# Schedule of the woven projections in the expert loop: order of late first-tile queries and gate blocks, weight stream order, and tick positions of the later phases and the tile-1 search

A Trainium2 kernel in raw Bass, reviewed for correctness before it was run.

## The reference

~~~python
import math
import jax, jax.numpy as jnp
from jax import lax
import numpy as np
D_MODEL = 1024
BATCH = 1
SEQ = 512
DEPTH = 1
DEC_BATCH = 8
DEC_SEQ = 1
PAST_LEN = 2048
PAGE_SIZE = 128
N_Q_HEADS = 8
N_KV_HEADS = 2
Q_PER_KV = N_Q_HEADS // N_KV_HEADS
HEAD_DIM = 64
WINDOW = 128
Q_BLOCK = 128
N_BUCKETS = 32
MAX_DISTANCE = 128
N_DELTA_HEADS = 4
DK = 128
DV = 128
CONV_W = 4
CHUNK = 64
N_KEYS = 128
N_EXPERTS = N_KEYS * N_KEYS
PEER_HEADS = 8
PEER_KEY_DIM = 256
PEER_HALF = PEER_KEY_DIM // 2
PEER_TOPK = 16
PEER_BLOCK = 256
RMS_EPS = 1e-6
N_ADA = 6
ATTN_Q_W = N_Q_HEADS * HEAD_DIM
ATTN_KV_W = N_KV_HEADS * HEAD_DIM
DELTA_QK_W = N_DELTA_HEADS * DK
DELTA_V_W = N_DELTA_HEADS * DV
CONV_DIM = 2 * DELTA_QK_W + DELTA_V_W
IN_WIDTHS = (ATTN_Q_W, ATTN_KV_W, ATTN_KV_W, CONV_DIM, N_DELTA_HEADS, N_DELTA_HEADS, DELTA_V_W, D_MODEL, D_MODEL)
IN_W = sum(IN_WIDTHS)
kernel_name = 'hybrid_swa_gdn_peer_step'
def _split(x, widths):
    points, acc = [], 0
    for w in widths[:-1]:
        acc += w
        points.append(acc)
    return jnp.split(x, points, axis=-1)
def _rmsnorm(x, g):
    xf = x.astype(jnp.float32)
    y = xf * lax.rsqrt(jnp.mean(xf * xf, axis=-1, keepdims=True) + RMS_EPS)
    return (y * g.astype(jnp.float32)).astype(x.dtype)
def _l2norm(x):
    return x * lax.rsqrt(jnp.sum(x * x, axis=-1, keepdims=True) + RMS_EPS)
def _rel_bucket(dist):
    n = jnp.maximum(dist, 0)
    max_exact = N_BUCKETS // 2
    nf = jnp.maximum(n, 1).astype(jnp.float32)
    large = max_exact + (jnp.log(nf / max_exact) / math.log(MAX_DISTANCE / max_exact)
                         * (N_BUCKETS - max_exact)).astype(jnp.int32)
    return jnp.where(n < max_exact, n, jnp.minimum(large, N_BUCKETS - 1))
def _swa_attend(q, k, v, q_pos, k_pos, sinks, rel_bias):
    nb, nq = q_pos.shape
    nk = k_pos.shape[1]
    dist = q_pos[:, :, None] - k_pos[:, None, :]
    valid = (dist >= 0) & (dist < WINDOW) & (k_pos[:, None, :] >= 0)
    bias = rel_bias.astype(jnp.float32)[_rel_bucket(dist)]
    bias = bias.reshape(nb, nq, nk, N_KV_HEADS, Q_PER_KV).transpose(0, 3, 4, 1, 2)
    logits = jnp.einsum('bnqhgd,bnkhd->bnhgqk', q.astype(jnp.float32), k.astype(jnp.float32)) * (HEAD_DIM ** -0.5)
    logits = jnp.where(valid[None, :, None, None], logits + bias[None], -jnp.inf)
    sink = sinks.astype(jnp.float32).reshape(N_KV_HEADS, Q_PER_KV)[None, None, :, :, None, None]
    m = jnp.maximum(jnp.max(logits, axis=-1, keepdims=True), sink)
    p = jnp.exp(logits - m)
    denom = jnp.sum(p, axis=-1, keepdims=True) + jnp.exp(sink - m)
    o = jnp.einsum('bnhgqk,bnkhd->bnqhgd', p / denom, v.astype(jnp.float32))
    return o.astype(q.dtype)
def _swa_prompt(q, k, v, sinks, rel_bias):
    B, L = q.shape[:2]
    nb = L // Q_BLOCK
    qb = q.reshape(B, nb, Q_BLOCK, N_KV_HEADS, Q_PER_KV, HEAD_DIM)
    def band(t):
        tp = jnp.concatenate([jnp.zeros((B, Q_BLOCK, N_KV_HEADS, HEAD_DIM), t.dtype), t], axis=1)
        prev = tp[:, :L].reshape(B, nb, Q_BLOCK, N_KV_HEADS, HEAD_DIM)
        cur = t.reshape(B, nb, Q_BLOCK, N_KV_HEADS, HEAD_DIM)
        return jnp.concatenate([prev, cur], axis=2)
    blk = jnp.arange(nb, dtype=jnp.int32)[:, None]
    q_pos = blk * Q_BLOCK + jnp.arange(Q_BLOCK, dtype=jnp.int32)[None]
    k_pos = (blk - 1) * Q_BLOCK + jnp.arange(2 * Q_BLOCK, dtype=jnp.int32)[None]
    o = _swa_attend(qb, band(k), band(v), q_pos, k_pos, sinks, rel_bias)
    return o.reshape(B, L, N_KV_HEADS, Q_PER_KV, HEAD_DIM)
def _swa_sample(q, k, v, k_buf, v_buf, sinks, rel_bias):
    T = q.shape[1]
    W = k_buf.shape[1]
    kc = jnp.concatenate([k_buf.astype(k.dtype), k], axis=1)
    vc = jnp.concatenate([v_buf.astype(v.dtype), v], axis=1)
    q_pos = PAST_LEN + jnp.arange(T, dtype=jnp.int32)
    k_pos = PAST_LEN - W + jnp.arange(W + T, dtype=jnp.int32)
    o = _swa_attend(q[:, None], kc[:, None], vc[:, None], q_pos[None], k_pos[None], sinks, rel_bias)[:, 0]
    return o, kc[:, -W:], vc[:, -W:]
def _short_conv(u, buf, w):
    L = u.shape[1]
    full = jnp.concatenate([buf.astype(u.dtype), u], axis=1)
    out = full[:, 0:L] * w[0]
    for i in range(1, CONV_W):
        out = out + full[:, i:i + L] * w[i]
    return jax.nn.silu(out), full[:, L:]
def _gated_delta(q, k, v, g, beta, s0):
    B, L, H, _ = q.shape
    C = min(CHUNK, L)
    n = -(-L // C)
    pad = n * C - L
    q = _l2norm(q) * (DK ** -0.5)
    k = _l2norm(k)
    if pad:
        pw = ((0, 0), (0, pad), (0, 0), (0, 0))
        q, k, v = jnp.pad(q, pw), jnp.pad(k, pw), jnp.pad(v, pw)
        g, beta = jnp.pad(g, pw[:3]), jnp.pad(beta, pw[:3])
    def chunks(t):
        t = t.reshape((B, n, C, H) + t.shape[3:])
        return jnp.moveaxis(t, (1, 3), (0, 2))
    qc, kc, vc, bc = chunks(q), chunks(k), chunks(v), chunks(beta)
    gc = jnp.cumsum(chunks(g), axis=-1)
    causal = jnp.tril(jnp.ones((C, C), bool))
    strict = jnp.tril(jnp.ones((C, C), bool), -1)
    diff = gc[..., :, None] - gc[..., None, :]
    decay = jnp.where(causal, jnp.exp(jnp.where(causal, diff, 0.0)), 0.0)
    kb = kc * bc[..., None]
    vb = vc * bc[..., None]
    lmat = jnp.where(strict, jnp.einsum('nbhcd,nbhsd->nbhcs', kb, kc) * decay, 0.0)
    eye = jnp.eye(C, dtype=jnp.float32)
    tmat = lax.linalg.triangular_solve(lmat + eye, jnp.broadcast_to(eye, lmat.shape),
                                       left_side=True, lower=True, unit_diagonal=True)
    u = jnp.einsum('nbhcs,nbhsd->nbhcd', tmat, vb)
    w = jnp.einsum('nbhcs,nbhsd->nbhcd', tmat, kb * jnp.exp(gc)[..., None])
    a_intra = jnp.where(causal, jnp.einsum('nbhcd,nbhsd->nbhcs', qc, kc) * decay, 0.0)
    def step(S, inp):
        q_i, k_i, u_i, w_i, a_i, g_i = inp
        v_new = u_i - jnp.einsum('bhcd,bhde->bhce', w_i, S)
        o = jnp.einsum('bhcd,bhde->bhce', q_i * jnp.exp(g_i)[..., None], S) + jnp.einsum('bhcs,bhse->bhce', a_i, v_new)
        g_last = g_i[..., -1]
        S = S * jnp.exp(g_last)[..., None, None] + jnp.einsum(
            'bhcd,bhce->bhde', k_i * jnp.exp(g_last[..., None] - g_i)[..., None], v_new)
        return S, o
    S, o = lax.scan(step, s0, (qc, kc, u, w, a_intra, gc))
    o = jnp.moveaxis(o, (0, 2), (1, 3)).reshape(B, n * C, H, DV)[:, :L]
    return o, S
def _peer(h, w_query, sub_keys, expert_u, expert_v):
    B, L, D = h.shape
    T = B * L
    blk = min(PEER_BLOCK, T)
    nblk = -(-T // blk)
    xt = jnp.pad(h.reshape(T, D), ((0, nblk * blk - T), (0, 0))).reshape(nblk, blk, D)
    def one_block(xb):
        qry = (xb @ w_query).reshape(blk, PEER_HEADS, 2, PEER_HALF).astype(jnp.float32)
        s = jnp.einsum('thpd,pkd->thpk', qry, sub_keys.astype(jnp.float32))
        sv, si = lax.top_k(s, PEER_TOPK)
        cand = sv[:, :, 0, :, None] + sv[:, :, 1, None, :]
        cidx = si[:, :, 0, :, None] * N_KEYS + si[:, :, 1, None, :]
        best, pos = lax.top_k(cand.reshape(blk, PEER_HEADS, PEER_TOPK * PEER_TOPK), PEER_TOPK)
        eidx = jnp.take_along_axis(cidx.reshape(blk, PEER_HEADS, PEER_TOPK * PEER_TOPK), pos, axis=-1)
        gate = jax.nn.softmax(best, axis=-1)
        u = expert_u[eidx]
        v = expert_v[eidx]
        act = jax.nn.gelu(jnp.einsum('td,thed->the', xb, u), approximate=False)
        return jnp.einsum('the,thed->td', (gate * act.astype(jnp.float32)).astype(v.dtype), v)
    out = lax.map(one_block, xt)
    return out.reshape(nblk * blk, D)[:T].reshape(B, L, D).astype(h.dtype)
def _layer(x, c, k_buf, v_buf, conv_buf, s0, rel_bias, p):
    B, L, _ = x.shape
    ada = jax.nn.silu(c) @ p['w_ada'] + p['b_ada']
    sh1, sc1, gt1, sh2, sc2, gt2 = [a[:, None, :] for a in jnp.split(ada, N_ADA, axis=-1)]
    h = _rmsnorm(x, p['g_pre_mix']) * (1.0 + sc1) + sh1
    proj = h @ p['w_in']
    aq, ak, av, conv_in, a_dec, b_beta, z, g_a, g_b = _split(proj, IN_WIDTHS)
    q = aq.reshape(B, L, N_KV_HEADS, Q_PER_KV, HEAD_DIM)
    k = ak.reshape(B, L, N_KV_HEADS, HEAD_DIM)
    v = av.reshape(B, L, N_KV_HEADS, HEAD_DIM)
    if k_buf is None:
        o_att = _swa_prompt(q, k, v, p['attn_sinks'], rel_bias)
        new_k, new_v = k[:, -WINDOW:], v[:, -WINDOW:]
        conv_buf = jnp.zeros((B, CONV_W - 1, CONV_DIM), conv_in.dtype)
        s0 = jnp.zeros((B, N_DELTA_HEADS, DK, DV), jnp.float32)
    else:
        o_att, new_k, new_v = _swa_sample(q, k, v, k_buf, v_buf, p['attn_sinks'], rel_bias)
    o_att = o_att.reshape(B, L, ATTN_Q_W)
    conv_out, new_conv = _short_conv(conv_in, conv_buf, p['w_conv'])
    dq, dk_, dv_ = _split(conv_out.astype(jnp.float32), (DELTA_QK_W, DELTA_QK_W, DELTA_V_W))
    g_log = -jnp.exp(p['a_log'].astype(jnp.float32)) * jax.nn.softplus(
        a_dec.astype(jnp.float32) + p['dt_bias'].astype(jnp.float32))
    beta = jax.nn.sigmoid(b_beta.astype(jnp.float32))
    o_d, s_new = _gated_delta(dq.reshape(B, L, N_DELTA_HEADS, DK), dk_.reshape(B, L, N_DELTA_HEADS, DK),
                              dv_.reshape(B, L, N_DELTA_HEADS, DV), g_log, beta, s0.astype(jnp.float32))
    o_d = _rmsnorm(o_d, p['delta_norm']) * jax.nn.silu(z.reshape(B, L, N_DELTA_HEADS, DV).astype(jnp.float32))
    o_d = o_d.reshape(B, L, DELTA_V_W).astype(x.dtype)
    merged = jax.nn.sigmoid(g_a) * (o_att @ p['w_att_out']) + jax.nn.sigmoid(g_b) * (o_d @ p['w_delta_out'])
    mix = merged @ p['w_out']
    x = x + gt1 * _rmsnorm(mix, p['g_post_mix'])
    h2 = _rmsnorm(x, p['g_pre_ffn']) * (1.0 + sc2) + sh2
    f = _peer(h2, p['w_query'], p['sub_keys'], p['expert_u'], p['expert_v'])
    x = x + gt2 * _rmsnorm(f, p['g_post_ffn'])
    return x, new_k, new_v, new_conv, s_new.astype(x.dtype)
def setup_inputs(seed: int = 0) -> dict:
    key = jax.random.key(seed)
    keys = iter(jax.random.split(key, 40))
    def nrm(shape, scale):
        return jax.random.normal(next(keys), shape, jnp.float32) * scale
    def gain(shape):
        return 1.0 + nrm(shape, 0.01)
    w_buf = min(WINDOW, PAST_LEN)
    x_prompt = nrm((BATCH, SEQ, D_MODEL), 1.0)
    x_sample = nrm((DEC_BATCH, DEC_SEQ, D_MODEL), 1.0)
    cache_swa_k = nrm((DEPTH, DEC_BATCH, w_buf, N_KV_HEADS, HEAD_DIM), 1.0)
    cache_swa_v = nrm((DEPTH, DEC_BATCH, w_buf, N_KV_HEADS, HEAD_DIM), 1.0)
    state_conv = nrm((DEPTH, DEC_BATCH, CONV_W - 1, CONV_DIM), 1.0)
    state_delta = nrm((DEPTH, DEC_BATCH, N_DELTA_HEADS, DK, DV), DK ** -0.5)
    c_prompt = nrm((BATCH, D_MODEL), 1.0)
    c_sample = nrm((DEC_BATCH, D_MODEL), 1.0)
    rel_bias = nrm((N_BUCKETS, N_Q_HEADS), 0.5)
    w_ada = nrm((DEPTH, D_MODEL, N_ADA * D_MODEL), 0.5 * D_MODEL ** -0.5)
    b_ada = nrm((DEPTH, N_ADA * D_MODEL), 0.01)
    g_pre_mix = gain((DEPTH, D_MODEL))
    g_post_mix = gain((DEPTH, D_MODEL))
    g_pre_ffn = gain((DEPTH, D_MODEL))
    g_post_ffn = gain((DEPTH, D_MODEL))
    w_in = nrm((DEPTH, D_MODEL, IN_W), D_MODEL ** -0.5)
    attn_sinks = nrm((DEPTH, N_Q_HEADS), 0.5)
    w_conv = nrm((DEPTH, CONV_W, CONV_DIM), CONV_W ** -0.5)
    a_log = jnp.log(jax.random.uniform(next(keys), (DEPTH, N_DELTA_HEADS), jnp.float32, 1.0, 16.0))
    dt_bias = nrm((DEPTH, N_DELTA_HEADS), 0.1)
    delta_norm = gain((DEPTH, DV))
    w_att_out = nrm((DEPTH, ATTN_Q_W, D_MODEL), ATTN_Q_W ** -0.5)
    w_delta_out = nrm((DEPTH, DELTA_V_W, D_MODEL), DELTA_V_W ** -0.5)
    w_out = nrm((DEPTH, D_MODEL, D_MODEL), D_MODEL ** -0.5)
    w_query = nrm((DEPTH, D_MODEL, PEER_HEADS * PEER_KEY_DIM), D_MODEL ** -0.5)
    sub_keys = nrm((DEPTH, 2, N_KEYS, PEER_HALF), PEER_HALF ** -0.5)
    expert_u = nrm((DEPTH, N_EXPERTS, D_MODEL), D_MODEL ** -0.5)
    expert_v = nrm((DEPTH, N_EXPERTS, D_MODEL), D_MODEL ** -0.5)
    return {'x_prompt': x_prompt, 'x_sample': x_sample, 'cache_swa_k': cache_swa_k, 'cache_swa_v': cache_swa_v,
            'state_conv': state_conv, 'state_delta': state_delta, 'c_prompt': c_prompt, 'c_sample': c_sample,
            'rel_bias': rel_bias, 'w_ada': w_ada, 'b_ada': b_ada, 'g_pre_mix': g_pre_mix, 'g_post_mix': g_post_mix,
            'g_pre_ffn': g_pre_ffn, 'g_post_ffn': g_post_ffn, 'w_in': w_in, 'attn_sinks': attn_sinks,
            'w_conv': w_conv, 'a_log': a_log, 'dt_bias': dt_bias, 'delta_norm': delta_norm,
            'w_att_out': w_att_out, 'w_delta_out': w_delta_out, 'w_out': w_out, 'w_query': w_query,
            'sub_keys': sub_keys, 'expert_u': expert_u, 'expert_v': expert_v}
def reference(x_prompt, x_sample, cache_swa_k, cache_swa_v, state_conv, state_delta, c_prompt, c_sample,
              rel_bias, w_ada, b_ada, g_pre_mix, g_post_mix, g_pre_ffn, g_post_ffn, w_in, attn_sinks,
              w_conv, a_log, dt_bias, delta_norm, w_att_out, w_delta_out, w_out, w_query, sub_keys,
              expert_u, expert_v):
    yp, ys = x_prompt, x_sample
    kp_l, vp_l, cp_l, sp_l, ks_l, vs_l, cs_l, ss_l = [], [], [], [], [], [], [], []
    for layer in range(DEPTH):
        p = dict(w_ada=w_ada[layer], b_ada=b_ada[layer], g_pre_mix=g_pre_mix[layer], g_post_mix=g_post_mix[layer],
                 g_pre_ffn=g_pre_ffn[layer], g_post_ffn=g_post_ffn[layer], w_in=w_in[layer],
                 attn_sinks=attn_sinks[layer], w_conv=w_conv[layer], a_log=a_log[layer], dt_bias=dt_bias[layer],
                 delta_norm=delta_norm[layer], w_att_out=w_att_out[layer], w_delta_out=w_delta_out[layer],
                 w_out=w_out[layer], w_query=w_query[layer], sub_keys=sub_keys[layer],
                 expert_u=expert_u[layer], expert_v=expert_v[layer])
        yp, kp, vp, cp, sp = _layer(yp, c_prompt, None, None, None, None, rel_bias, p)
        ys, ks, vs, cs, ss = _layer(ys, c_sample, cache_swa_k[layer], cache_swa_v[layer], state_conv[layer],
                                    state_delta[layer], rel_bias, p)
        kp_l.append(kp); vp_l.append(vp); cp_l.append(cp); sp_l.append(sp)
        ks_l.append(ks); vs_l.append(vs); cs_l.append(cs); ss_l.append(ss)
    new_k_prompt = jnp.stack(kp_l)
    new_v_prompt = jnp.stack(vp_l)
    new_conv_prompt = jnp.stack(cp_l)
    new_delta_prompt = jnp.stack(sp_l)
    new_k_sample = jnp.stack(ks_l)
    new_v_sample = jnp.stack(vs_l)
    new_conv_sample = jnp.stack(cs_l)
    new_delta_sample = jnp.stack(ss_l)
    return (yp, ys, new_k_prompt, new_v_prompt, new_conv_prompt, new_delta_prompt,
            new_k_sample, new_v_sample, new_conv_sample, new_delta_sample)
_drawn_inputs = setup_inputs
def setup_inputs(seed=0):
    import zlib
    import numpy as np
    out = dict(_drawn_inputs(seed))
    spreads = {}
    factors = {'g_pre_mix': 2.936,
     'g_post_mix': 3.274,
     'g_post_ffn': 8.0,
     'attn_sinks': 5.99,
     'delta_norm': 2.963}
    for name, (base, spread) in spreads.items():
        noise = np.random.default_rng([zlib.crc32(name.encode()), seed]).standard_normal(out[name].shape)
        drawn = base * np.exp(spread * noise) if base else spread * noise
        out[name] = __import__('jax').numpy.asarray(drawn.astype(out[name].dtype))
    for name, factor in factors.items():
        out[name] = (out[name] * factor).astype(out[name].dtype)
    return out
~~~

## The kernel before

This version deadlocked:

~~~text
DeadlockException: Deadlock detected!
simulate(): machine quiescent with 22 timeline(s) still parked — deadlock:
  core 0 I-12222: parked on SemWait { wait: SyncWait { sync_type: semaphore, id: 104, ant_name: Some("w_used"), wait_mode: sem_ge_imm, wait_value: Some(110), wait_reg: None }, receive_overhead_ns: 0 }
  core 0 I-13835: parked on SemWait { wait: SyncWait { sync_type: semaphore, id: 196, ant_name: Some("sc_ready"), wait_mode: sem_ge_imm, wait_value: Some(3), wait_reg: None }, receive_overhead_ns: 11 }
  core 0 I-260: parked on SemWait { wait: SyncWait { sync_type: semaphore, id: 241, ant_name: Some("ring_used6"), wait_mode: sem_ge_imm, wait_value: Some(5), wait_reg: None }, receive_overhead_ns: 8 }
  core 0 I-3395: parked on SemWait { wait: SyncWait { sync_type: semaphore, id: 206, ant_name: Some("dots_done"), wait_mode: sem_ge_imm, wait_value: Some(35), wait_reg: None }, receive_overhead_ns: 8 }
  core 0 I-3397: parked on DeviceAcquire { device: Engine { engine: Activation, component: WAIT_STAGE }, role: OTHER, parts: DeviceParts { mask: 65535, mode: 0 } }
  core 0 I-9255: parked on DeviceAcquire { device: Engine { engine: PE, component: WAIT_STAGE }, role: OTHER, parts: DeviceParts { mask: 65535, mode: 0 } }
  core 0 I-9255: parked on SemWait { wait: SyncWait { sync_type: semaphore, id: 208, ant_name: Some("diag_ready"), wait_mode: sem_ge_imm, wait_value: Some(35), wait_reg: None }, receive_overhead_ns: 29 }
[cut]
~~~

Parts that the change does not touch are left out, as marked.

~~~python
from contextlib import ExitStack
from collections import namedtuple
import numpy as np
import concourse.bass as bass
from concourse import mybir
ALU = mybir.AluOpType
ACT = mybir.ActivationFunctionType
AX = mybir.AxisListType
F32 = mybir.dt.float32
U32 = mybir.dt.uint32
P = 128
D = 1024
KT = D // P
SEQ = 512
NT = SEQ // P
NB = 8
TOK = SEQ + NB
CUT = SEQ // 2
PARTS = ((0, CUT), (CUT, TOK))
HQ, HD = 8, 64
HG = 4
DH = 4
CT_N = 12
WIN = 128
NAT_W = 264
PH = 8
TOPK = 16
NKEY = 128
SLOTS = 7
NQ = 4
EPS = 1e-6
NEG = -1e30
B_ADA1, B_CONV, B_Q, B_Z, B_GA, B_GB, B_ADA2, B_ATT, B_OD, B_QRY = 16, 12, 4, 4, 8, 8, 32, 4, 4, 16
EARLY, BEHIND, AHEAD = 3, [1] * B_CONV + [2, 1, 1, 1], [1, 2] * DH
GATES = [("z", m) for m in range(B_Z)] + [("a", m) for m in range(4)] + [g for m in range(4) for g in (("a", 4 + m), ("b", 2 * m), ("b", 2 * m + 1))]
def front_order():
    later = iter(range(B_ADA1, B_ADA1 + B_ADA2))
    order = [("ada", m) for m in range(B_ADA1)] + [("ada", next(later)) for _ in range(EARLY)]
    for m, block in enumerate([("c", m) for m in range(B_CONV)] + [("q", m) for m in range(B_Q)]):
        order += [block] + [("ada", next(later)) for _ in range(BEHIND[m])]
    for m, block in enumerate(GATES):
        order += [("ada", next(later)) for _ in range(AHEAD[m] if m < len(AHEAD) else 0)] + [block]
    return order
C_ID, C_LE, C_GT, C_ONE, C_LVL, C_IOTA, C_P8, C_8P, C_E4 = 0, 128, 256, 384, 512, 1408, 1424, 1432, 1560
C_W = 1592
K_CONV, K_DN, K_SINK, K_ALOG, K_DT, K_SINKS = 0, 48, 49, 57, 61, 65
K_W = 66
NCOND = 1 + NB
CHUNK = 4
class Steps:
    def __init__(self, eng, own):
        self.eng, self.own, self.n = eng, own, {}
    def __call__(self, ins, sem=None):
        sem = self.own if sem is None else sem
        ins.then_inc(sem, 1)
        self.n[sem.name] = self.n.get(sem.name, 0) + 1
        self.eng.wait_ge(sem, self.n[sem.name])
class Ring:
    def __init__(self, eng, banks, full, free):
        self.eng, self.banks, self.full, self.free, self.n = eng, banks, full, free, 0
    def to_fill(self):
        if self.n >= len(self.banks):
            self.eng.wait_ge(self.free, self.n - len(self.banks) + 1)
        self.n += 1
        return self.banks[(self.n - 1) % len(self.banks)]
    def to_read(self):
        self.eng.wait_ge(self.full, self.n + 1)
        self.n += 1
        return self.banks[(self.n - 1) % len(self.banks)]
def build(nc, I, O):
    with ExitStack() as ctx:
        def sb(name, shape, dt=F32):
            return ctx.enter_context(nc.sbuf_tensor(name, shape, dt))
        def sem(name):
            return ctx.enter_context(nc.semaphore(name))
# ... lines 76 to 91 left out
        def at(lo, *shape):
            v = arena[:, lo:lo + int(np.prod(shape))]
            if len(shape) == 2:
                v = v.rearrange("p (a b) -> p a b", b=shape[1])
            if len(shape) == 3:
                v = v.rearrange("p (a b c) -> p a b c", b=shape[1], c=shape[2])
            return v
# ... lines 99 to 135 left out
        s_g1, s_s2, s_a2 = at(Z0, D)[0:NB], at(GB0, D)[0:NB], at(GB0 + D, D)[0:NB]
        v_g2, s_g2 = at(Z0, D), at(HT0 + 3136, D)[0:NB]
        h2_all = [at(GB0 + 3136, D), at(HT0 + 3136, D), at(QT0, D), at(Z0 + D, D), at(QT0 + D, D)]
        t1 = h2_all[0]
        h2T = [at(X0 + 3 * D, KT, P), at(GB0, KT, TOK - P)]
        qry0 = at(X0 + D, 2 * PH, P)
        qryL = [at(GA0, PH, TOK - P), at(HT0, PH, TOK - P)]
        ring = [at(CT0 + 2 * D * i, 2 * D) for i in range(5)] + [at(E0, 2 * D), at(R0 + 6144, 2 * D)]
        sc = at(R0 + 4096, 2 * PH * NKEY)
        rep = [at(R0 + D * j, D) for j in range(NQ)]
        h2sb = at(GB0, D)
        E4g = at(E0 + 2 * D, 2, 4 * NQ * 32)
        X1 = E0 + 3136
        spare = at(X1, 2, NKEY)
        sv, si = at(X1 + 256, 2, TOPK), at(X1 + 288, 2, TOPK).bitcast(U32)
        sif, pf, ee = at(X1 + 320, 2, TOPK), at(X1 + 352, 2, TOPK), at(X1 + 384, 2, TOPK)
        pint = at(X1 + 416, 2, TOPK).bitcast(U32)
        best, pos = at(X1 + 448, TOPK), at(X1 + 464, TOPK).bitcast(U32)
        gexp, pick = at(X1 + 480, TOPK), at(X1 + 496, 2, TOPK)
        nbest, gsum = at(X1 + 528, 1), at(X1 + 529, 1)
        qs = at(X1 + 536, 2, PH * NB)
        HIT0 = X1 + 680
        hit, cand, cand2 = at(HIT0, 2, TOPK, TOPK), at(HIT0 + 512, TOPK * TOPK), at(HIT0 + 768, TOPK * TOPK)
        t2 = at(HIT0, D)
        S = delta[:, 0:256].rearrange("p (a j m) -> p a j m", a=2, j=NQ)
        egs = delta[:, 256:320].rearrange("p (a c) -> p a c", a=2)
        cur = delta[:, 320:352].bitcast(U32).rearrange("p (a c) -> p a c", a=2)
        scs = at(GB0 + D, 2, NKEY)
        def sm(lo, n):
            return small[:, lo:lo + n]
        ssx, rstd, eps, eps128 = sm(0, 8), sm(8, 8), sm(16, 1), sm(17, 1)
        mx8, nm8, sm8, es8 = sm(18, 8), sm(26, 8), sm(34, 8), sm(42, 8)
        gg = sm(50, 20).rearrange("p (t h) -> p t h", h=DH)
        beta = sm(70, 20).rearrange("p (t h) -> p t h", h=DH)
        gtmp, gtmp2 = (sm(a, 20).rearrange("p (t h) -> p t h", h=DH) for a in (90, 110))
        ealog = sm(130, 4)
        ex = sm(134, 48)
        nbeg = sm(182, 16)
        rms4 = sm(198, 4)
        lt64 = sm(206, 64)
        dot = sm(270, 8).rearrange("p (a j) -> p a j", j=NQ)
        gel = sm(278, 8).rearrange("p (a j) -> p a j", j=NQ)
        svv = sm(318, 32)
        dbank = [ctx.enter_context(nc.psum_tensor(f"dbank{i}", [P, 512], F32)) for i in range(4)]
        abank = [ctx.enter_context(nc.psum_tensor(f"abank{i}", [P, 512], F32)) for i in range(2)]
        fsum = [ctx.enter_context(nc.psum_tensor(f"fsum{i}", [P, 512], F32)) for i in range(2)]
        def sums_of(t):
            return fsum if ORDER.index(t) % 2 == 0 else dbank[0:2]
        names = """dring_full dring_free aring_full aring_free w_used consts_in cols_in cT_in x_in wnat_in bias_in
            cst_in keyc_in valc_in sdel_in wfirst_in0 wfirst_in1 wfirst_in2 wlater_in0 wlater_in1 xr0_in xr_in skt_in silu_c ss_ready rms_ready rstd_ready xn_ready hT_ready
            conv_in conv_out silu_out sq_ready rn_ready l2_done nat_ready rels_ready qT_ready kT_ready ext_ready ext_out
            gx_ready beta_ready g_ready nm_ready exp_done prob_ready probT_ready att_done lt_ready kTs_ready
            ex_ready  mg_ready E_ready L_ready lm_ready a2_ready wt_ready S_ready r_ready vn_ready qs_ready
            o_ready orms_ready on_ready od_done sg_ready sa_ready sp_ready sn_ready vd_ready sd_ready ods_done xs_ready merged0_ready merged_ready rows_in brow_in mrow_ready mrows_ready mod_out mod_in mod_in_later smod_in ada_ready shift_ready gate_ready
            g2_in sg2_in mx_ready mr_ready fs_ready fr_ready h2_ready h2T_ready qry_ready  sc_ready scs_ready best_ready gexp_ready eg_ready
            egs_ready cur_ready E4g_ready rep_ready h2sb_ready dots_done gelu_done diag_ready f_out y_ready
            out_small out_k out_delta out_deltas out_y dve_step act_step pool_step""".split()
        s = namedtuple("Semaphores", names)(*(sem(n) for n in names))
        w_full = [sem(f"w_full{i}") for i in range(9)]
        ring_in = [sem(f"ring_in{i}") for i in range(SLOTS)]
        ring_used = [sem(f"ring_used{i}") for i in range(SLOTS)]
        ROWS = [P] * NT + [NB]
        COL = [t * P for t in range(NT)] + [SEQ]
        def tcols(t):
            return slice(COL[t], COL[t] + ROWS[t])
        UNITS = [(t, h) for t in range(NT - 1) for h in range(PH)] + [(NT, 0)] + [(NT - 1, h) for h in range(PH)]
        TICKS = [(u, t, h, k) for u, (t, h) in enumerate(UNITS) for k in range(8 if t < NT else 4)]
        ORDER = [0, 1, 2, NT, NT - 1]
        LATER = [NT, 1, 2, 3]
        def first_tick(i):
            return i == 0 or TICKS[i - 1][1] != TICKS[i][1]
        def last_tick(i):
            return i == len(TICKS) - 1 or TICKS[i + 1][1] != TICKS[i][1]
        def ended(i, behind):
            if 0 <= i - behind < len(TICKS) and last_tick(i - behind):
                return TICKS[i - behind][1]
            return None
        def slots(t, k):
            return [(2 * (k // 4) + e, k % 4) for e in range(2)] if t < NT else [(2 * (k % 2) + e, k // 2) for e in range(2)]
        def replicated(i):
            for t in range(NT - 1):
                b = max(n for n, x in enumerate(TICKS) if x[1] == t)
                if i in (b - 3, b - 2, b + 1, b + 2):
                    return t + 1, (b - 3, b - 2, b + 1, b + 2).index(i)
            return None
        def unit_of(t, h):
            return UNITS.index((t, h))
        def rows(t):
            return slice(0, P if t < NT else NB)
        SC_AT = {2: 0, 3: 1, 4: 2, 6: 3}
        OD_FROM, GATE_FROM, MIX_FROM = 0, 8, 25
        GATE_AT = {GATE_FROM + 2 * m: m for m in range(KT)}
        FIRST_AT = {GATE_FROM + 1 + 2 * m: PH + m for m in range(PH)}
        NORMAL = {36: 0, 37: 1, 39: 2, 41: 3}
        SECOND = {38: 0, 40: 1, 42: 2, 43: 3}
        TURN = {40: 0, 42: 1, 44: 2, 45: 3}
        QUERY = {(46 + 2 * m if m < 8 else 63 + 3 * (m - 8)): m for m in range(2 * PH)}
        def mixes_at(i):
            e, n = divmod(i - MIX_FROM, 3)
            return [(e, x) for x in ((0, 1), (2,), (3,))[n]] if 0 <= e < 4 else []
        def scores_at(i):
            u, t, h, k = TICKS[i]
            if FIRST_AT.get(i - 1, 0) % 4 == 3:
                return 0, FIRST_AT[i - 1] // 4
            if QUERY.get(i - 1, 0) % 4 == 3:
                return 1, QUERY[i - 1] // 4
            if 1 <= t < NT - 1 and k == 4 and h in SC_AT:
                return t + 1, SC_AT[h]
            return None
        LATE = unit_of(1, 0)
        def pieces(u, t, k):
            if u + 2 >= len(UNITS):
                return []
            if t == NT:
                return [(u + 2, p) for p in ((0, 1), (2,), (3,), (4,))[k]]
            if u + 2 == LATE:
                return [(LATE, p) for p in {6: (0, 1), 7: (2, 3)}.get(k, ())]
            if u + 1 == LATE:
                return [(LATE, 4)] if k == 0 else ([(LATE + 1, k - 1)] if k < 6 else [])
            return [(u + 2, k)] if k < 5 else []
        def exp_at(u, t, k):
            if u + 1 == LATE and k == 0:
                return LATE
            if u + 2 < len(UNITS) and u + 2 != LATE and k == (3 if t == NT else 5 if u + 1 == LATE else 4):
                return u + 2
            return None
        def select_at(u, k):
            return u + 1 < len(UNITS) and k == (1 if u + 1 == LATE else 0)
        MEANS = []
        for i in range(64):
            for e, n in mixes_at(i):
                if e == 3:
                    MEANS.append(("n", n))
            if i in NORMAL:
                MEANS.append(("x", NORMAL[i]))
        def mean_at(kind, n):
            return 3 + MEANS.index((kind, n))
        N_BR = B_ADA1 + B_CONV + B_Q + B_Z + B_GA + B_GB + B_ADA2
        N_OD = N_BR + B_ATT
        N_QRY = N_OD + B_OD
        N_AGAIN = N_QRY + B_QRY + B_GB
        N_AHEAD = N_BR - 4
        PLACE = ([n % 5 if n < N_AHEAD else n % 4 for n in range(N_QRY)] + [5, 6, 7, 8] * 2 + [0, 1, 2, 3] * 8)
        STREAM = (list(range(N_QRY + 8)) + [n for m in range(PH) for n in (front_order().index(("b", m)), N_QRY + 8 + m)]
                  + list(range(N_QRY, N_QRY + B_QRY)))
        USED = (list(range(N_OD)) + [N_QRY + 5 + m for m in range(B_OD)] + [N_OD + 1 + m for m in range(8)]
                + list(range(N_QRY + 9, N_AGAIN + B_QRY + 1)))
        def loads(n):
            return PLACE[:n + 1].count(PLACE[n])
        block = ctx.enter_context(nc.Block())
        @block.gpsimd
        def _(pool):
            step = Steps(pool, s.pool_step)
            def row(lo, n):
                return bass.AP(tensor=I["rows"].tensor, offset=lo, ap=[[0, NCOND], [1, n]])
            pool.dma_start(cT[:, :, :], I["cT"]).then_inc(s.cT_in, 16)
            pool.dma_start(x_t[:, 0:NT, :], I["x"].rearrange("(t p) d -> p t d", p=P)).then_inc(s.x_in, 16)
            pool.dma_start(x_t[0:NB, NT, :], I["xs"]).then_inc(s.x_in, 16)
            pool.dma_start(consts[:, :], I["consts"]).then_inc(s.consts_in, 16)
            pool.dma_start(brow1, row(0, 2 * D)).then_inc(s.rows_in, 16)
            pool.dma_start(grow, row(6 * D, 4 * D)).then_inc(s.rows_in, 16)
            pool.dma_start(onehot[:, :], I["onehot"]).then_inc(s.consts_in, 16)
            pool.dma_start(cols[:, :], I["cols"]).then_inc(s.cols_in, 16)
            pool.dma_start(relx[0:32, :], I["rel"]).then_inc(s.cols_in, 16)
            pool.dma_start(cst, I["cst"]).then_inc(s.cst_in, 16)
            pool.wait_ge(s.ada_ready, 1)
            pool.dma_start(brow2, row(2 * D, 4 * D)).then_inc(s.brow_in, 16)
            pool.dma_start(wnat, I["wnat"]).then_inc(s.wnat_in, 16)
            pool.dma_start(skt[:, :, :], I["skt"]).then_inc(s.skt_in, 16)
            pool.wait_ge(s.conv_out, CT_N)
            pool.dma_start(O["convp"], cpo[:, :, :]).then_inc(s.out_small, 16)
            pool.dma_start(O["convs"], cso).then_inc(s.out_small, 16)
            pool.wait_ge(s.nat_ready, NT + 1)
            for c0, cache, win, last in ((0, "kc", "ks", "kp"), (P, "vc", "vs", "vp")):
                pool.dma_start(O[win][:, 0:WIN - 1, :], I[cache][:, 1:WIN, :]).then_inc(s.out_k, 16)
                pool.dma_start(O[win][:, WIN - 1, :], nat[0:NB, NT, c0:c0 + P]).then_inc(s.out_k, 16)
                pool.dma_start(O[last], nat[:, NT - 1, c0:c0 + P]).then_inc(s.out_small, 16)
            pool.wait_ge(s.out_k, 64)
            pool.dma_start(keyc, O["ks"].rearrange("b w c -> w b c")).then_inc(s.keyc_in, 16)
            pool.dma_start(valc, O["vs"].rearrange("b w c -> w b c")).then_inc(s.valc_in, 16)
            pool.wait_ge(s.ext_ready, 1)
            pool.dma_start(I["skew"], bext[:, :].unsqueeze(1).to_broadcast([HQ, P, 384])).then_inc(s.ext_out, 16)
            pool.wait_ge(s.ext_out, 16)
            pool.wait_ge(s.l2_done, 2 * DH)
            pool.dma_start(bias, bass.AP(tensor=I["skew"].tensor, offset=P - 1,
                                         ap=[[383, P], [P * 384, HQ], [1, 256]])).then_inc(s.bias_in, 16)
            pool.wait_ge(s.mrows_ready, 8)
            pool.dma_start(I["mod"], mrow2).then_inc(s.mod_out, 16)
            pool.wait_ge(s.mod_out, 16)
            pool.dma_start(sdel, I["sdel"]).then_inc(s.sdel_in, 16)
            pool.wait_ge(s.sd_ready, 1)
            pool.dma_start(O["deltas"], sdel).then_inc(s.out_deltas, 16)
            pool.wait_ge(s.S_ready, NT + 1)
            pool.dma_start(O["deltap"], delta[:, :]).then_inc(s.out_delta, 16)
            n = 0
            for i, (u, t, h, k) in enumerate(TICKS):
                if k == 0:
                    pool.wait_ge(s.egs_ready, u + 1)
                    if t < NT:
                        idx = egs[:, u % 2, :].rearrange("p (j e k) -> p j e k", e=2, k=4)[:, :, 0, :]
                        made = pool.tensor_copy(cur[:, u % 2, :].rearrange("p (j k) -> p j k", k=4), idx)
                    else:
                        made = pool.tensor_copy(cur[:, u % 2, 0:8], egs[:, u % 2, 0:8])
                    made.then_inc(s.cur_ready, 1)
                    pool.wait_ge(s.cur_ready, u + 1)
                for j, kk in slots(t, k):
                    if n >= SLOTS:
                        pool.wait_ge(ring_used[n % SLOTS], n // SLOTS)
                    c = 4 * j + kk if t < NT else 4 * kk + j
                    pool.indirect_dma_start(ring[n % SLOTS], None, I["euv"],
                                            bass.IndirectOffsetOnAxis(cur[:, u % 2, c:c + 1], 0)).then_inc(ring_in[n % SLOTS], 16)
                    n += 1
            pool.wait_ge(s.out_small, 64)
            pool.wait_ge(s.out_delta, 16)
            pool.wait_ge(s.out_deltas, 16)
        @block.scalar
        def _(act):
            step = Steps(act, s.act_step)
            aring = Ring(act, abank, s.aring_full, s.aring_free)
            A = act.activation
            def empty(dst, cols_from=slice(0, 512), rows=slice(0, P), func=ACT.Copy, **kw):
                b = aring.to_read()
                src = b[rows, cols_from]
                if len(dst.shape) == 3:
                    src = src.rearrange("p (a q) -> p a q", q=dst.shape[2])
                step(A(dst, src, func, **kw), s.aring_free)
            act.wait_ge(s.cT_in, 16)
            step(A(cT[:, :, :], cT[:, :, :], ACT.Silu), s.silu_c)
            for t in range(NT + 1):
                act.wait_ge(s.ss_ready, t + 1)
                step(A(rstd[0:ROWS[t], t:t + 1], ssx[0:ROWS[t], t:t + 1], ACT.Sqrt, bias=eps[0:ROWS[t], :], scale=1.0 / D), s.rms_ready)
            for t in range(NT + 1):
                act.wait_ge(s.rstd_ready, t + 1)
                step(A(x_t[0:ROWS[t], t, :], x_t[0:ROWS[t], t, :], ACT.Copy, scale=rstd[0:ROWS[t], t:t + 1]), s.xn_ready)
# ... lines 370 to 498 left out
            def root_f(t):
                r = rows(t)
                act.wait_ge(s.fs_ready, ORDER.index(t) + 1)
                step(A(rstd[r, 7:8], ssx[r, 7:8], ACT.Sqrt, bias=eps[r, :], scale=1.0 / D), s.fr_ready)
            def summed(t, n):
                r, f = rows(t), sums_of(t)
                act.wait_ge(s.y_ready, ORDER.index(t))
                act.wait_ge(ring_used[(n - 1) % SLOTS], (n - 1) // SLOTS + 1)
                step(A(t1[r, 0:512], f[0][r, :], ACT.Copy))
# ... lines 508 to 522 left out
            def query(m):
                b = aring.to_read()
                step(A(qryL[m // PH][:, m % PH, :], b[:, 0:TOK - P], ACT.Copy))
                step(A(qs[:, m % 2, NB * (m // 2):NB * (m // 2) + NB], b[:, SEQ - P:TOK - P], ACT.Copy), s.aring_free)
                act.sem_inc(s.qry_ready, 1)
# ... lines 528 to 532 left out
            def best_exp(u):
                r = slice(0, P if UNITS[u][0] < NT else PH * NB)
                act.wait_ge(s.best_ready, u + 1)
                A(gexp[r, :], best[r, :], ACT.Exp, bias=nbest[r, :], accum_out=gsum[r, :]).then_inc(s.gexp_ready, 1)
            def select(u):
                if u >= 2:
                    act.wait_ge(s.cur_ready, u - 1)
                    act.wait_ge(s.E4g_ready, u - 1)
                wide = 32 if UNITS[u][0] < NT else 16
                empty(egs[:, u % 2, 0:wide], slice(0, wide))
                act.sem_inc(s.egs_ready, 1)
# ... lines 544 to 547 left out
            def woven(i):
                if i < 0 or i >= len(TICKS):
                    return
                u, t, h, k = TICKS[i]
                if scores_at(i):
                    scores(*scores_at(i))
                if OD_FROM <= i < OD_FROM + KT:
                    empty(gbL[:, i - OD_FROM, :], slice(0, TOK - P))
                if i in GATE_AT:
                    if GATE_AT[i] >= 2:
                        act.wait_ge(s.merged_ready, GATE_AT[i] - 1)
                    empty(gate_b[:, GATE_AT[i] % 2, :], slice(0, TOK - P), func=ACT.Sigmoid)
                    act.sem_inc(s.gate_ready, 1)
                if i in FIRST_AT:
                    first_query(FIRST_AT[i])
                for e, n in mixes_at(i):
                    mixed(LATER[n], e)
                    if e == 3:
                        means(LATER[n], h2_all[LATER[n]], at(GB0 + 2 * D, D))
                if i in NORMAL:
                    act.wait_ge(s.xs_ready, NORMAL[i] + 2)
                    means(LATER[NORMAL[i]], x_t[:, LATER[NORMAL[i]], :], at(GB0 + 2 * D, D) if NORMAL[i] < 2 else at(GA0, D))
                if i in TURN:
                    turned(LATER[TURN[i]])
                if i in QUERY:
                    query(QUERY[i])
                if replicated(i):
                    replicate(replicated(i)[1])
                if t == 1 and h == 5 and k == 2:
                    for g in range(2):
                        empty(h2sb[:, g * 512:(g + 1) * 512])
                    act.sem_inc(s.h2sb_ready, 1)
                if t == 1 and h == 7 and k == 4:
                    empty(scs[0:PH * NB, :, :], slice(0, 2 * NKEY), slice(0, PH * NB))
                    act.sem_inc(s.scs_ready, 1)
            act.wait_ge(s.out_deltas, 16)
# ... lines 584 to 625 left out
        def _(pe):
# ... lines 627 to 631 left out
            def weights():
                n = USED.index(stream[0])
                pe.wait_ge(w_full[PLACE[n]], 16 * loads(n))
                stream[0] += 1
# ... lines 636 to 639 left out
            def project(x, parts=PARTS):
                w = weights()
                for i, (lo, hi) in enumerate(parts):
                    b = aring.to_fill()
                    for k in range(KT):
                        last = mm(b[:, 0:hi - lo], w[:, k, :], x[:, k, lo:hi], k == 0, k == KT - 1)
                        if i == 0 and k == 0:
                            block_before_used(last)
                    last.then_inc(s.aring_full, 1)
            mod_at, mod_bank = [0], [None]
            def modulation(blocks):
                for _ in range(blocks):
# ... lines 652 to 656 left out
                    for j in range(CHUNK):
                        last = pe.matmul(mod_bank[0][32 * j:32 * j + NCOND, half * 256:half * 256 + 256], cT[:, at_, :],
                                         w[:, j * 256:(j + 1) * 256], start=at_ == 0 and half == 0,
                                         stop=at_ == KT - 1 and half == 1, skip_group_check=True)
                        if j == 0:
                            block_before_used(last)
                    if at_ == KT - 1 and half == 1:
                        if mod_at[0] == B_ADA1:
                            pe.wait_ge(s.consts_in, 32)
# ... lines 666 to 730 left out
            for blk in range(NT):
# ... lines 732 to 743 left out
                parts = [(h, c) for h in range(HQ) for c in ((1,) if blk == 0 else (0, 1))]
                for i in range(len(parts) // 4):
                    b = aring.to_fill()
                    for e, (h, c) in enumerate(parts[4 * i:4 * i + 4]):
# ... lines 748 to 820 left out
            def attended():
                w = weights()
                for c in range(2):
                    for lo, hi in PARTS:
                        b = dring.to_fill()
                        for k in range(4):
                            last = mm(b[:, 0:hi - lo], w[:, 4 * c + k, :], attT[:, k, lo:hi], k == 0, k == 3)
                            if c == 0 and lo == 0 and k == 0:
                                block_before_used(last)
                        last.then_inc(s.dring_full, 1)
# ... lines 831 to 915 left out
            def other_deltas(c):
# ... lines 917 to 919 left out
                for k in range(4):
                    last = mm(b[:, 0:TOK - P], held[0][:, 4 * (c % 2) + k, :], odT[:, k, P:TOK], k == 0, k == 3)
                    if c % 2 == 0 and k == 0:
                        block_before_used(last)
                last.then_inc(s.aring_full, 1)
# ... lines 925 to 964 left out
            def turned(t):
                pe.wait_ge(s.h2_ready, [0, *LATER].index(t) + 1)
                if t == NT:
                    b = aring.to_fill()
# ... lines 969 to 978 left out
            def scores(t, g):
                pe.wait_ge(s.qry_ready, 4 * g + 4 + (2 * PH if t else 0))
                b = aring.to_fill()
                for e in range(4):
                    m = 4 * g + e
                    q = qry0[:, m, :] if t == 0 else qryL[m // PH][:, m % PH, (t - 1) * P:t * P]
                    last = mm(b[:, e * P:(e + 1) * P], q, skt[:, m % 2, :])
                last.then_inc(s.aring_full, 1)
            def select(u):
                pe.wait_ge(s.eg_ready, u + 1)
                b = aring.to_fill()
                if UNITS[u][0] < NT:
                    for j in range(NQ):
                        for k in range(4):
# ... lines 993 to 1006 left out
            def woven(i):
                u, t, h, k = TICKS[i]
                if OD_FROM <= i < OD_FROM + KT:
                    if i == OD_FROM:
                        pe.wait_ge(s.od_done, NT)
                        pe.wait_ge(s.ods_done, 1)
                    other_deltas(i - OD_FROM)
                if scores_at(i):
                    scores(*scores_at(i))
                if i in GATE_AT:
                    project(hT, ((P, TOK),))
                if i in FIRST_AT:
                    first_query()
                for e, n in mixes_at(i):
                    pe.wait_ge(s.merged_ready, KT)
                    mix(LATER[n], e)
                if i in TURN:
                    turned(LATER[TURN[i]])
                if i in QUERY:
                    pe.wait_ge(s.h2T_ready, NT + 1)
                    query()
                if replicated(i):
                    replicate(*replicated(i))
                if t == 1 and h == 5 and k == 2:
                    for g in range(2):
                        b = aring.to_fill()
                        mm(b[:, :], consts[0:NB, C_8P:C_8P + P], h2_all[NT][0:NB, g * 512:(g + 1) * 512]).then_inc(s.aring_full, 1)
                if t == 1 and h == 7 and k == 4:
                    pe.wait_ge(s.qry_ready, 4 * PH)
                    b = aring.to_fill()
                    for e in range(2):
                        last = mm(b[0:PH * NB, e * P:(e + 1) * P], qs[:, e, :], skt[:, e, :])
                    last.then_inc(s.aring_full, 1)
            turned(0)
# ... lines 1041 to 1051 left out
            for i, (u, t, h, k) in enumerate(TICKS):
                if first_tick(i) and ORDER.index(t) >= 2:
                    pe.wait_ge(s.f_out, ORDER.index(t) - 1)
                out = sums_of(t)
                for j, kk in slots(t, k):
                    pe.wait_ge(s.diag_ready, n + 1)
                    for e in range(2):
                        v = ring[n % SLOTS][:, D + 512 * e:D + 512 * e + 512]
                        if t < NT:
                            to = 32 * ((j + 2 * e) % NQ)
                            last = pe.matmul(out[e][to:to + 32, :], S[:, n // NQ % 2, n % NQ, :], v,
                                             start=h == 0 and kk == 0, stop=h == PH - 1 and kk == 3, skip_group_check=True)
                        else:
                            last = pe.matmul(out[e][0:NB, :], S[:, n // NQ % 2, n % NQ, 0:NB], v,
                                             start=kk == 0 and j == 0, stop=kk == 1 and j == NQ - 1, skip_group_check=True)
                    last.then_inc(ring_used[n % SLOTS], 1)
                    n += 1
# ... lines 1069 to 1072 left out
        def _(sp):
            def load(n):
                if PLACE[n] in PLACE[:n]:
                    sp.wait_ge(s.w_used, USED[n - 1 - PLACE[:n][::-1].index(PLACE[n])] + 1)
                fetch(n)
            def fetch(n):
                sp.dma_start(wplace[PLACE[n]], I["wstream"][STREAM[n]]).then_inc(w_full[PLACE[n]], 16)
            def first_quarter(e):
                sp.dma_start(wfirst[e % 3], I["wout"][e]).then_inc((s.wfirst_in0, s.wfirst_in1, s.wfirst_in2)[e % 3], 16)
            def later_quarter(e):
                sp.dma_start(wlater[e % 2], I["wout"][e]).then_inc((s.wlater_in0, s.wlater_in1)[e % 2], 16)
            for n in range(N_QRY):
                load(n)
            sp.wait_ge(s.wt_ready, NT * 7)
# ... lines 1087 to 1096 left out
            sp.wait_ge(s.mx_ready, 4)
            for n in range(N_QRY, N_AGAIN):
                load(n)
            sp.wait_ge(s.w_used, USED[N_AGAIN - 3] + 1)
# ... lines 1101 to 1132 left out
        def _(dve):
            step = Steps(dve, s.dve_step)
            dring = Ring(dve, dbank, s.dring_full, s.dring_free)
            TT, TS, STT, TTR = dve.tensor_tensor, dve.tensor_scalar, dve.scalar_tensor_tensor, dve.tensor_tensor_reduce
            copy, recip = dve.tensor_copy, dve.reciprocal
            def bc(v, axis, n):
                shape = list(v.shape)
                shape.insert(axis, n)
                return v.unsqueeze(axis).to_broadcast(shape)
# ... lines 1142 to 1156 left out
            def modulation(c):
                v, half = c // 2, slice(512 * c, 512 * (c + 1))
                out, bias_ = (mrow1[:, half], brow1[:, half]) if v < 2 else (
                    mrow2[:, 512 * (c - 4):512 * (c - 3)], brow2[:, 512 * (c - 4):512 * (c - 3)])
                gain = {1: 0, 2: 1, 4: 2, 5: 3}.get(v)
                done = s.mrow_ready if v < 2 else s.mrows_ready
                j = c % CHUNK
# ... lines 1164 to 1478 left out
            def search(u, piece):
                t, h = UNITS[u]
                r = slice(0, P if t < NT else PH * NB)
                if piece < 2:
                    if piece == 0:
# ... lines 1484 to 1522 left out
            def gate_pattern(u):
                dve.wait_ge(s.egs_ready, u + 1)
                if u >= 2:
                    dve.wait_ge(s.diag_ready, 2 * [x[0] for x in TICKS].index(u - 1))
                if UNITS[u][0] < NT:
                    g_ = egs[:, u % 2, :].rearrange("p (j e k) -> p j e k", e=2, k=4)[:, :, 1, :]
                    TT(E4g[:, u % 2, :].rearrange("p (j k m) -> p j k m", k=4, m=32), bc(g_, 3, 32),
# ... lines 1530 to 1533 left out
            def square_sum(t):
                r = rows(t)
                dve.wait_ge(s.f_out, ORDER.index(t) + 1)
                TTR(t2[r, :], t1[r, :], t1[r, :], 1.0, 0.0, ALU.mult, ALU.add, ssx[r, 7:8]).then_inc(s.fs_ready, 1)
                dve.wait_ge(s.fs_ready, ORDER.index(t) + 1)
            def finish(t):
                r = rows(t)
# ... lines 1541 to 1544 left out
                g2 = v_g2[r, :] if t < NT else s_g2
                dve.wait_ge(s.fr_ready, ORDER.index(t) + 1)
                step(recip(rstd[r, 7:8], rstd[r, 7:8]))
                step(STT(t1[r, :], t1[r, :], rstd[r, 7:8], g2, ALU.mult, ALU.mult))
                TT(x_t[r, t, :], x_t[r, t, :], t1[r, :], ALU.add).then_inc(s.y_ready, 1)
            def woven(i):
                if i - 2 in GATE_AT:
                    other_gate(GATE_AT[i - 2])
                if i in NORMAL:
                    if NORMAL[i] == 0:
                        dve.wait_ge(s.xr_in, 32)
                        dve.wait_ge(s.smod_in, 48)
                        dve.wait_ge(s.mod_in_later, 48)
                    normal_part(LATER[NORMAL[i]], mean_at("n", NORMAL[i]))
                if i in SECOND:
                    second_part(LATER[SECOND[i]], mean_at("x", SECOND[i]))
            for u in range(2):
                for piece in range(5):
# ... lines 1563 to 1565 left out
            for i, (u, t, h, k) in enumerate(TICKS):
                if t == NT and k == 0:
                    dve.wait_ge(s.h2sb_ready, 1)
                for j, kk in slots(t, k):
                    if t < NT and h == 0 and kk == 0:
                        dve.wait_ge(s.rep_ready, 8 * t + 2 * j + 2)
                    if n >= 2 * NQ:
# ... lines 1573 to 1580 left out
                for unit, piece in pieces(u, t, k):
                    search(unit, piece)
                if k == (5 if t < NT else 2) and u + 1 < len(UNITS):
                    gate_pattern(u + 1)
                if ended(i, 4) is not None:
# ... lines 1586 to 1589 left out
def layout(a):
# ... lines 1591 to 1597 left out
    parts = {"c": blocks(conv), "q": blocks(aq[:, pair]), "z": blocks(z), "a": blocks(g_a), "b": blocks(g_b), "ada": ada}
    wstream = np.concatenate([np.stack([parts[kind][m] for kind, m in front_order()]), halves(a["w_att_out"][0][pair]),
                              halves(a["w_delta_out"][0]), blocks(a["w_query"][0])], axis=0)
    tile = lambda v: v.reshape(-1, P).T
    cols = np.concatenate(
        [
         a["w_conv"][0].reshape(4, CT_N, P).transpose(2, 1, 0).reshape(P, -1), tile(a["delta_norm"][0]),
         np.broadcast_to(a["attn_sinks"][0], (P, 8)), np.broadcast_to(a["a_log"][0], (P, 4)), np.broadcast_to(a["dt_bias"][0], (P, 4)),
         np.tile(a["attn_sinks"][0], 16)[:, None]], axis=1)
# ... lines 1607 to 1639 left out
OUTS = {"yp": (SEQ, D), "ys": (NB, D), "kp": (WIN, P), "vp": (WIN, P), "convp": (P, CT_N, 3), "deltap": (P, 512),
        "ks": (NB, WIN, P), "vs": (NB, WIN, P), "convs": (P, CT_N, NB, 3), "deltas": (P, DH, NB, P)}
def kernel(**inputs):
# ... lines 1643 to 1647 left out
    ins = {k: nc.dram_tensor("in_" + k, v.shape, F32, kind="ExternalInput").ap() for k, v in arrays.items()}
    ins["skew"] = nc.dram_tensor("skew", (HQ, P, 384), F32, kind="Internal").ap()
    ins["mod"] = nc.dram_tensor("mod", (NCOND, 4 * D), F32, kind="Internal").ap()
    outs = {k: nc.dram_tensor("out_" + k, v, F32, kind="ExternalOutput").ap() for k, v in OUTS.items()}
# ... lines 1652 to 1662 left out
~~~

## The change

The expert loop hides the remaining projections, mixes, norms and queries between its ticks. The late first-tile query blocks now come one tick before their gate blocks instead of one tick after, so the scores for heads 4 and 5 exist before the search that needs them. The weight stream is reordered to match, and mixing, normalising, turning and querying all move one tick later. The search for the first unit of tile 1 and its exponential and selection move one tick later too, so they still follow their scores.

~~~diff
--- before.py
+++ after.py
@@ -222,15 +222,15 @@
             return UNITS.index((t, h))
         def rows(t):
             return slice(0, P if t < NT else NB)
         SC_AT = {2: 0, 3: 1, 4: 2, 6: 3}
-        OD_FROM, GATE_FROM, MIX_FROM = 0, 8, 25
+        OD_FROM, GATE_FROM, MIX_FROM = 0, 9, 26
         GATE_AT = {GATE_FROM + 2 * m: m for m in range(KT)}
-        FIRST_AT = {GATE_FROM + 1 + 2 * m: PH + m for m in range(PH)}
-        NORMAL = {36: 0, 37: 1, 39: 2, 41: 3}
-        SECOND = {38: 0, 40: 1, 42: 2, 43: 3}
-        TURN = {40: 0, 42: 1, 44: 2, 45: 3}
-        QUERY = {(46 + 2 * m if m < 8 else 63 + 3 * (m - 8)): m for m in range(2 * PH)}
+        FIRST_AT = {GATE_FROM - 1 + 2 * m: PH + m for m in range(PH)}
+        NORMAL = {37: 0, 38: 1, 40: 2, 42: 3}
+        SECOND = {39: 0, 41: 1, 43: 2, 44: 3}
+        TURN = {41: 0, 43: 1, 45: 2, 46: 3}
+        QUERY = {(47 + 2 * m if m < 8 else 64 + 3 * (m - 8)): m for m in range(2 * PH)}
         def mixes_at(i):
             e, n = divmod(i - MIX_FROM, 3)
             return [(e, x) for x in ((0, 1), (2,), (3,))[n]] if 0 <= e < 4 else []
         def scores_at(i):
@@ -248,20 +248,20 @@
                 return []
             if t == NT:
                 return [(u + 2, p) for p in ((0, 1), (2,), (3,), (4,))[k]]
             if u + 2 == LATE:
-                return [(LATE, p) for p in {6: (0, 1), 7: (2, 3)}.get(k, ())]
+                return [(LATE, p) for p in ((0, 1) if k == 7 else ())]
             if u + 1 == LATE:
-                return [(LATE, 4)] if k == 0 else ([(LATE + 1, k - 1)] if k < 6 else [])
+                return [(LATE, 2), (LATE, 3)] if k == 0 else [(LATE, 4)] if k == 1 else [(LATE + 1, k - 2)] if k < 7 else []
             return [(u + 2, k)] if k < 5 else []
         def exp_at(u, t, k):
-            if u + 1 == LATE and k == 0:
+            if u + 1 == LATE and k == 1:
                 return LATE
-            if u + 2 < len(UNITS) and u + 2 != LATE and k == (3 if t == NT else 5 if u + 1 == LATE else 4):
+            if u + 2 < len(UNITS) and u + 2 != LATE and k == (3 if t == NT else 6 if u + 1 == LATE else 4):
                 return u + 2
             return None
         def select_at(u, k):
-            return u + 1 < len(UNITS) and k == (1 if u + 1 == LATE else 0)
+            return u + 1 < len(UNITS) and k == (2 if u + 1 == LATE else 0)
         MEANS = []
         for i in range(64):
             for e, n in mixes_at(i):
                 if e == 3:
@@ -275,9 +275,9 @@
         N_QRY = N_OD + B_OD
         N_AGAIN = N_QRY + B_QRY + B_GB
         N_AHEAD = N_BR - 4
         PLACE = ([n % 5 if n < N_AHEAD else n % 4 for n in range(N_QRY)] + [5, 6, 7, 8] * 2 + [0, 1, 2, 3] * 8)
-        STREAM = (list(range(N_QRY + 8)) + [n for m in range(PH) for n in (front_order().index(("b", m)), N_QRY + 8 + m)]
+        STREAM = (list(range(N_QRY + 8)) + [n for m in range(PH) for n in (N_QRY + 8 + m, front_order().index(("b", m)))]
                   + list(range(N_QRY, N_QRY + B_QRY)))
         USED = (list(range(N_OD)) + [N_QRY + 5 + m for m in range(B_OD)] + [N_OD + 1 + m for m in range(8)]
                 + list(range(N_QRY + 9, N_AGAIN + B_QRY + 1)))
         def loads(n):
~~~

## The check

The check is the build for the chip, then a run in the instruction-level simulator with its race detector on. The run must end, and the outputs must be finite and agree with the reference within bounds. The ways it can end:

A. it passes
B. a data race: two accesses to the same memory (SBUF, PSUM or DRAM) that nothing orders, a PSUM bank conflict among them
C. a semaphore race: a wait that different increments can meet, or an increment or clear that is not ordered with a wait and can change what the wait sees
D. deadlock or hang: instructions wait on each other for ever, whether the build finds the cycle, the simulator stops, or the run times out
E. NaN or inf turns up in an output or on the way
F. wrong values: finite, but they differ from the reference by more than the check allows
G. a read of memory that was never written or still holds another tile's data, or an access out of bounds
H. the build refuses the kernel: no space, an operand or instruction that the hardware rules do not allow, or a check of the builder such as low-precision accumulation
I. the chip stops the program with an error

## The review, before the run

**The old deadlock.** Each tick has two slots, so `diag_ready` 35 and `dots_done` 35 both mean tick 17. The vector engine sat in `search(4, 0)` at tick 16, waiting for `sc_ready` 3.

The old `FIRST_AT` put query 11 at tick 15 and `scores(0, 2)` at tick 16. PE had finished `woven(16)`, so query 11 had already been evacuated. ACT had therefore done `woven(15)` but not `woven(16)`. ACT runs `woven(i - 1)` after the gelus of tick i.

Scores woven at tick s can thus serve a search at tick s+1 or later, because the dots of that tick precede the search.

**New score distances.**
- Query 11 is at tick 14 and `scores(0, 2)` at 15, for the search at 16. Safe.
- `scores(0, 3)` is at 23, for unit 6 at 32. Safe.
- Later query 3 is at 53 and `scores(1, 0)` at 54. The first pieces for LATE are at u=6, k=7, tick 55. Safe.
- `scores(1, 1)` is at 62 for tick 64, `scores(1, 2)` at 74 for 80, `scores(1, 3)` at 86 for 96. Safe.
- `scores(2, 0)` at 84 still precedes `scores(1, 3)`, as before. ACT passes tick 87 well before DVE reaches tick 96, since slot reuse bounds the lead.

**Search, exp, select for LATE.** Pieces 0,1 / 2,3 / 4 fall at ticks 55/56/57, exp at 57, select at 58, `gate_pattern(8)` at 61. Unit 9 takes pieces at k=2..6, exp at k=6, select at tick 64. Every piece appears once, and select-to-piece-4 spacing stays four ticks.

**Weight stream.** N_QRY=92 and N_AGAIN=116. Load 100+2m is now query 8+m and load 101+2m is gate m. PE takes them at ticks 8+2m and 9+2m, positions 101..116. Both orders agree.

Load 100 waits for `w_used` 98 (tick 2) and load 103 for 101 (tick 8). Load 104 waits for 102 (tick 9). From load 104 to load 115, load n waits for count n-2 and is used at position n+1, so there is no cycle. The Trainium skill's TensorE page says matmuls complete in program order, which supports the release made on the next block's first matmul.

**aring order.** At tick 15 and at tick 23 PE fills scores then gate, and ACT reads scores then gate. Tick 61 has a query plus a replicate. Tick 64 has select, query and replicate. The excess fills need ACT one tick ahead. Seven gather slots allow that: tick 65 needs slots through 131, so release of 124 (tick 62).

**Gates and mixing.** Gate m at 9+2m needs `other_gate(m-2)` at DVE tick 7+2m. The last `other_gate` is at tick 25, and mix at 26 waits for `merged_ready` KT. Means at 35..37 feed NORMAL 37, SECOND 39, TURN 41, with gaps of at least two ticks. The last TURN at 46 is evacuated on ACT tick 47, before the first QUERY matmul is released.

**Reused memory.** Scratch at GB0+2D ends at tick 38, before h2T[1] is written from 41. Scratch at GA0 ends at 42, before qryL[0] at 47. hT is last read at 23, and its overwriters seen here come at 41 and 64.

**Least trusted.** This is the sync-queue code after `sp.wait_ge(s.w_used, USED[N_AGAIN - 3] + 1)`. The threshold is still 115, and the finished set is the same fourteen blocks (seven queries, seven gates). But load 115 was query 15 and is now gate 7.

If a hidden later load into place 3 or hT is released by `qry_ready` 16 or `sc_ready` 4, gate 7 could still be reading it. If it is released by `merged_ready` or the last `gate_ready`, the new order covers the query, the scores and the gate together. The lines are not shown. What PE, ACT and DVE do after tick 17 was also never exercised by the previous run.

Numerics and shapes are unchanged, and no new operand form appears.

Chances: A 52%, B 19%, C 3%, D 12%, E 2%, F 7%, G 3%, H 1%, I 1%.

Forecast: A.

## The result

The version passed the check. It also gave the right result on a Trainium2 chip.

## Why

**The distance from scores to search.** The earlier run decides this place. PE waits with `pe.wait_ge(s.diag_ready, n + 1)`, so `diag_ready` 35 is slot 34, the first slot of tick 17. The vector engine was parked on `sc_ready` 3. `pieces` puts piece 0 of unit 4 at tick 16, and head 4 needs score group 2.

In the vector engine's order, the dots of tick 16 come first, then that search, then the dots of tick 17. ScalarE was parked on `dots_done` 35, the first dots of tick 17, with the evacuation of group 2 still ahead of it. ScalarE thus waited for dots that lie behind the search, and the search waited for scores that lie behind the dots.

PE was not the holder. The sync queue was parked on `w_used` 110, the wait of load 112, so load 111's wait for 109 had been met. Position 109 was the old gate block of tick 16, and PE's `woven` runs `scores` before it.

Now query 11 is at tick 14 and `scores(0, 2)` at tick 15. The dots that ScalarE needs before that evacuation are those of tick 16. The line `for j, kk in slots(t, k):` stands before `for unit, piece in pieces(u, t, k):`, so they are made before the search blocks.

**The first unit of tile 1.** `QUERY` moved one tick later: query 3 is at 53 and `scores(1, 0)` at 54. `[(LATE, p) for p in ((0, 1) if k == 7 else ())]` moves the search to tick 55, one tick after its scores again. Had `QUERY` moved while the pieces stayed at k = 6, scores and search would both stand at tick 54, the same distance that deadlocked at tick 16. That variant was not run.

The remaining pieces fall at 56 and 57, the exponential at 57 and the selection at 58. `gate_pattern(8)` is at 61 and waits for `egs_ready`.

**The weight stream.** `weights()` waits on a place and a load number, not on a kind of block. PE now takes query 8+m at tick 8+2m and gate m at tick 9+2m. `for n in (N_QRY + 8 + m, front_order().index(("b", m)))` loads them in that order. Without this swap every wait would still be met, but each projection would multiply by the other's weights. The values would be finite and wrong (not run).

**Reuse of weight places.** From load 104 to load 115, the last whose `load(n)` is printed, load n waits for count n-2. The first matmul at position n-2 supplies that count, and load n is used at position n+1. No block waits for itself. `USED[N_AGAIN - 3] + 1` is still 115 and is still met at tick 22. The same seven queries and seven gates are finished by then. Only the block that starts there has changed, from gate 7 to query 15.

**Gates, then mixing.** The last `other_gate` is at tick 25, and mixing starts at 26 behind `pe.wait_ge(s.merged_ready, KT)`. `MIX_FROM`, `NORMAL`, `SECOND` and `TURN` all move by one. `MEANS` is built from the mixes and `NORMAL`, so it keeps its order and the numbers from `mean_at` stay right.

**Two banks at tick 64.** A selection, a query and a replicate need more fills in one tick than the ring has banks. Every fill after the second needs ScalarE to free a bank. If ScalarE does that after the gelus of tick 65, it needs gathers through slot 131. Those reuse slots released through number 124, at tick 62, so PE's stall at 64 closes no cycle.

**What is not settled.** ScalarE's order within a tick is inferred from the earlier stop. What the sync queue loads after `w_used` 115 is not printed. The race detector found nothing there, but which wait covers gate 7 is open. Whether every shift was needed was not tried.

## On a chip

A simulator pass alone leaves open engine timing on silicon; the Trainium skill's PSUM page says, for instance, that two engines meeting in one bank and quadrant at the same time raise an error (status 1004) and can give wrong data. Here the chip run gave the right result too, which is evidence for the timing of that run and no proof for every timing.

## The review in hindsight

The forecast was right. The step that decided it was the rule drawn from the old stop: "Scores woven at tick s can thus serve a search at tick s+1 or later, because the dots of that tick precede the search." The review then applied that rule to every group that moved, including 54 against 55 for the first unit of tile 1, where there is no tick to spare. It also matched the swapped stream against the swapped ticks, which no semaphore would have done.

One detail is incomplete. The review says of hT that "its overwriters seen here come at 41 and 64". But `means(LATER[n], h2_all[LATER[n]], ...)` already reads `h2_all[1]`, at `HT0 + 3136`, at tick 35, so something writes that range earlier. This is harmless if those writes are the mix results: PE runs gate 7 at tick 23, before any mix at 26, and ScalarE drains a mix only after its matmul.

The place named as least trusted was a fair reserve: the same 14 blocks are finished, but a different block follows.

## What to carry to other kernels

When work of several engines is woven into one tick loop, work out for each product how many ticks must lie between producer and consumer, given the order of steps inside a tick on each engine. Recheck that number for every pair when a table of tick positions moves, because moving only one side can close a cycle. When the order of consumption changes, compare it block by block with the order of loading: waits that count blocks do not see which block arrived.
